# A change to a kernel

A Trainium2 kernel in Tile. Each change is traced through the code before it is run; then its result is given, and at the end why.

## The inputs

From the reference program:

~~~python
D_MODEL = 1024
BATCH = 1
SEQ = 1024
DEPTH = 1
HEAD_DIM = 64
ROPE_THETA = 10000.0
RMS_EPS = 1e-6
NEG_INF = -1e30
Q_BLOCK = 64
A_HEADS = 8
IDX_HEADS = 8
IDX_DIM = 32
DSA_TOPK_MAX = 256
B_HEADS = 8
B_KV_HEADS = 2
B_GROUP = B_HEADS // B_KV_HEADS
CMP_LEN = 32
CMP_STRIDE = 16
CMP_HIDDEN = 128
SLC_LEN = 64
SLC_TOPN = 16
WINDOW = 512
N_GROUPS = 4
EXPERTS_PER_GROUP = 8
N_EXPERTS = N_GROUPS * EXPERTS_PER_GROUP
TOP_K_INNER = 2
D_EXPERT = 256
MOE_BLOCK = 256
IN_SPLITS = (A_HEADS * HEAD_DIM, HEAD_DIM, HEAD_DIM, IDX_HEADS * IDX_DIM, IDX_DIM, IDX_HEADS,
             B_HEADS * HEAD_DIM, 6 * B_KV_HEADS * HEAD_DIM, 3 * B_HEADS, D_MODEL, D_MODEL)
IN_WIDTH = sum(IN_SPLITS)
SPLIT_POINTS = tuple(int(v) for v in np.cumsum(IN_SPLITS)[:-1])
kernel_name = "hybrid_dsa_nsa_hmoe_block"
_drawn_inputs = setup_inputs
def setup_inputs(seed: int = 0) -> dict:
    key = jax.random.key(seed)
    ks = jax.random.split(key, 24)
    def nrm(k, shape, scale):
        return jax.random.normal(k, shape, jnp.float32) * scale
    cmp_in = CMP_LEN * HEAD_DIM
    a_w = A_HEADS * HEAD_DIM
    b_w = B_HEADS * HEAD_DIM
    offs = jax.random.randint(ks[1], (BATCH, 1), 0, 1024, dtype=jnp.int32)
    return {
        "x": nrm(ks[0], (BATCH, SEQ, D_MODEL), 1.0),
        "positions": offs + jnp.arange(SEQ, dtype=jnp.int32)[None, :],
        "norm_mix": 1.0 + nrm(ks[2], (DEPTH, D_MODEL), 0.02),
        "w_in": nrm(ks[3], (DEPTH, D_MODEL, IN_WIDTH), D_MODEL ** -0.5),
        "pe_k": nrm(ks[4], (DEPTH, CMP_LEN, HEAD_DIM), 0.1),
        "w1_k": nrm(ks[5], (DEPTH, cmp_in, CMP_HIDDEN), cmp_in ** -0.5),
        "w2_k": nrm(ks[6], (DEPTH, CMP_HIDDEN, HEAD_DIM), CMP_HIDDEN ** -0.5),
        "pe_v": nrm(ks[7], (DEPTH, CMP_LEN, HEAD_DIM), 0.1),
        "w1_v": nrm(ks[8], (DEPTH, cmp_in, CMP_HIDDEN), cmp_in ** -0.5),
        "w2_v": nrm(ks[9], (DEPTH, CMP_HIDDEN, HEAD_DIM), CMP_HIDDEN ** -0.5),
        "w_br_a": nrm(ks[10], (DEPTH, a_w, D_MODEL), a_w ** -0.5),
        "w_br_b": nrm(ks[11], (DEPTH, b_w, D_MODEL), b_w ** -0.5),
        "w_out": nrm(ks[12], (DEPTH, D_MODEL, D_MODEL), D_MODEL ** -0.5),
        "norm_ffn": 1.0 + nrm(ks[13], (DEPTH, D_MODEL), 0.02),
        "w_group": nrm(ks[14], (DEPTH, D_MODEL, N_GROUPS), D_MODEL ** -0.5),
        "b_group": nrm(ks[15], (DEPTH, N_GROUPS), 0.01),
        "w_expert": nrm(ks[16], (DEPTH, D_MODEL, N_EXPERTS), D_MODEL ** -0.5),
        "b_expert": nrm(ks[17], (DEPTH, N_EXPERTS), 0.01),
        "w_gate_up": nrm(ks[18], (DEPTH, N_EXPERTS, D_MODEL, 2 * D_EXPERT), D_MODEL ** -0.5),
        "w_down": nrm(ks[19], (DEPTH, N_EXPERTS, D_EXPERT, D_MODEL), D_EXPERT ** -0.5),
        "norm_final": 1.0 + nrm(ks[20], (D_MODEL,), 0.02),
    }
def setup_inputs(seed=0):
    import zlib
    import numpy as np
    out = dict(_drawn_inputs(seed))
    spreads = {}
    factors = {'norm_mix': 3.276,
     'pe_k': 5.996,
     'b_group': 64.0,
     'b_expert': 21.233,
     'norm_final': 8.713,
     'pe_v': 5.172,
     'norm_ffn': 4.67}
    for name, (base, spread) in spreads.items():
        noise = np.random.default_rng([zlib.crc32(name.encode()), seed]).standard_normal(out[name].shape)
        drawn = base * np.exp(spread * noise) if base else spread * noise
        out[name] = jnp.asarray(drawn.astype(out[name].dtype))
    for name, factor in factors.items():
        out[name] = (out[name] * factor).astype(out[name].dtype)
    return out
~~~

## The kernel

This version passes the check below. Parts that the changes do not touch are left out, as marked.

~~~python
import math
from contextlib import ExitStack
import numpy as np
import concourse.bass as bass
import concourse.tile as tile
from concourse import mybir
from concourse.masks import make_identity
F32 = mybir.dt.float32
F32R = mybir.dt.float32r
BF = mybir.dt.bfloat16
I32 = mybir.dt.int32
U32 = mybir.dt.uint32
# ... lines 13 to 15 left out
PSUM = bass.MemoryType.PSUM
DRAM = bass.MemoryType.DRAM
P = 128
S = 1024
D = 1024
# ... lines 21 to 64 left out
HALVES = ((slice(0, 64), slice(64, 128)), (slice(64, 128), slice(0, 64)))
# ... lines 66 to 86 left out
def emit(tc, A):
# ... lines 88 to 90 left out
    def mkpool(stack, name, bufs=1, **kw):
# ... lines 92 to 117 left out
    ident = cst.tile([P, P], F32, name="ident")
    make_identity(nc, ident)
    identr = cst.tile([P, P], F32R, name="identr")
    dve.tensor_copy(identr, ident)
    identb = cst.tile([P, P], BF, name="identb")
    dve.tensor_copy(identb, ident)
    def dtap(src, offset, ap):
        return bass.AP(tensor=src.tensor, offset=src.offset + offset, ap=ap)
    pm = ExitStack()
    small = mkpool(pm, "small", side="left")
    vA = small.tile([P, NT, 64], F32, name="vA")
    qiN = small.tile([P, NT, 8, 32], F32, name="qbias")
    gat = small.tile([P, NT, 24], F32, name="gat")
    st1 = small.tile([P, 6], F32, name="st1")
# ... lines 132 to 147 left out
    def load_chunk(cols, eng):
# ... lines 149 to 151 left out
        for k in range(0, KD, 2):
# ... lines 153 to 157 left out
            w = slice(0, W)
            act.activation(hi[:, k:k + 2, w], raw[:, :, w], AF.Copy)
            eng.tensor_tensor(lo[:, k:k + 2, w], raw[:, :, w], f32(hi[:, k:k + 2, w]), op=OP.subtract)
# ... lines 161 to 169 left out
    def prefetch(n=1):
        if not coming and chunks:
            coming.append(load_chunk(*chunks.pop(0)))
            coming.append(0)
            coming.append(None)
# ... lines 175 to 210 left out
    def rope(pl, out, src, t, H, half, eng=(nc.vector, nc.vector)):
        step = 32 // half
        tb = [P, H, 2, half]
        cs = cos[:, t, ::step][:, None, None, :].to_broadcast(tb)
        sn = sin[:, t, ::step][:, None, None, :].to_broadcast(tb)
        a = pl.tile([P, H, 2, half], F32, name=f"ra{H}_{half}", bufs=1)
        b = pl.tile([P, H, 2, half], F32, name=f"rb{H}_{half}", bufs=1)
        eng[0].tensor_tensor(a, src, cs, op=OP.mult)
        eng[1].tensor_tensor(b, src, sn, op=OP.mult)
        (eng + (dve, dve))[2].tensor_tensor(out[:, :, 0], a[:, :, 0], b[:, :, 1], op=OP.subtract)
        (eng + (dve, dve))[3].tensor_tensor(out[:, :, 1], a[:, :, 1], b[:, :, 0], op=OP.add)
    def list_part(pl, t, j, pos_, bufs=2):
# ... lines 223 to 244 left out
    pc = ExitStack()
    cp = mkpool(pc, "cp", side="right", reuse_waits="tile")
    with ExitStack() as pa:
# ... lines 248 to 251 left out
        def load_x(t):
            xt = xp.tile([P, D], F32, name="xt", bufs=NX)
            sp.dma_start(xt, A["x"][0, t * P:(t + 1) * P, :])
            xts.append(xt)
# ... lines 256 to 260 left out
        T2 = [cp.tile([P, 2, S + 1], F32, name=f"T2{j}") for j in range(2)]
        def rope_tables():
# ... lines 263 to 266 left out
            pps = ps1.tile([P, 512], F32, name="tr", bufs=2)
            pe.transpose(pps[:, :NT], posf, ident[:NT, :NT])
# ... lines 269 to 273 left out
            dve.tensor_tensor(ang, pos[:, :, None].to_broadcast([P, NT, 32]),
                              inv[:, None, :].to_broadcast([P, NT, 32]), op=OP.mult)
# ... lines 276 to 293 left out
        for g in ((0,), (1,), (2, 3), (4, 5), (6, 7)):
            xgs = {}
            for t in g:
# ... lines 297 to 300 left out
                xgs[t] = xp.tile([P, D], F32, name="xg", bufs=NXN)
                if t not in DVN:
                    pool.tensor_tensor(xgs[t], xts[t], gmix, op=OP.mult)
            w_ = slice(g[0], g[-1] + 1)
            dve.tensor_scalar(rs[:, w_], ss[:, w_], 1.0 / D, EPS, op0=OP.mult, op1=OP.add)
            rsqrt(rt, rs[:, w_], rs[:, w_], len(g))
            for t in g:
                xg = xgs[t]
                if t in DVN:
                    dve.scalar_tensor_tensor(xg, xts[t], rs[:, t:t + 1], gmix, op0=OP.mult, op1=OP.mult)
                else:
                    dve.tensor_scalar(xg, xg, rs[:, t:t + 1], None, op0=OP.mult)
                tr = ps1.tile([P, 1024], F32, name="s2", bufs=2)
                for k in range(KD):
                    pe.transpose(tr[:, k * P:(k + 1) * P], xg[:, k * P:(k + 1) * P], ident)
                trv = tr.rearrange("p (k n) -> p k n", k=KD)
                step_ = 4 if t < HSP else KD
                for k in range(0, KD, step_):
                    ks_ = slice(k, k + step_)
                    hs = hTh[:, ks_, t * P:(t + 1) * P]
                    act.activation(hs, trv[:, ks_], AF.Copy)
                    dve.tensor_tensor(hTl[:, ks_, t * P:(t + 1) * P], trv[:, ks_], f32(hs), op=OP.subtract)
                ps = project(t, hi, lo, W0)
                act.copy(raw[:, t], ps[:, 256:W0])
                kd = cp.tile([P, 2, 2, 64], F32, name="kvd", bufs=2)
                act.copy(kd.rearrange("p j h d -> p (j h d)"), ps[:, :256])
                def post(t=t, kd=kd):
                    c = t * P
                    at = (slice(1 + c, 1 + c + P), slice(c, c + P))
                    tr = ps1.tile([P, 512], F32, name="tr", bufs=2)
                    for j in range(2):
                        pe.transpose(tr[:, j * P:(j + 1) * P], kd[:, j].rearrange("p a b -> p (a b)"), ident)
                    for h, (r, o) in enumerate(HALVES):
                        act.copy(T2[0][r, h, at[h]], tr[r, :P])
                        act.copy(T2[0][o, h, at[1 - h]], tr[r, :P])
                    for h, (r, o) in enumerate(HALVES):
                        dve.tensor_copy(T2[1][r, h, at[h]], tr[r, P:2 * P])
                        dve.tensor_copy(T2[1][o, h, at[1 - h]], tr[r, P:2 * P])
                late.append(post)
                if t == 3:
                    rope_tables()
    w1 = []
    w1p = mkpool(pc, "w1p", side="left", reuse_waits="tile")
    for j, nm in enumerate(("k", "v")):
        w1.append(w1p.tile([P, 16, P], F32, name=f"w1{nm}"))
        tc.keep_in_program_order(sp.dma_start(w1[j], dtap(A["w1_" + nm], 0, [[P, P], [P * P, 16], [1, P]])))
    w2 = cp.tile([P, 2, 64], F32, name="w2")
    w2d = cp.tile([P, 2, 64], F32, name="w2d")
    pen = cp.tile([16, 2, P], F32, name="pen")
    for j, nm in enumerate(("k", "v")):
        act.dma_start(w2[:, j], A["w2_" + nm][0])
        act.dma_start(pen[:, j], A["pe_" + nm][0].rearrange("(a b) d -> a (b d)", b=2))
    dve.tensor_copy(w2d, w2[:, 0:1, :].to_broadcast([P, 2, 64]))
    kc = small.tile([P, 2, 2, 64], F32R, name="kc")
    vc = small.tile([64, 2, 64], F32, name="vc")
    zs = {}
    onesf = cp.tile([P, 1], F32, name="onesf")
    dve.memset(onesf, 1.0)
    ZE = dve
    def compress_pe(j):
        tr = ps1.tile([P, 512], F32, name="tr", bufs=2)
        pe.transpose(tr[:, :16], pen[:, j], ident[:16, :16])
        peT = cp.tile([P, 16], F32, name="peT", bufs=2)
        dve.tensor_copy(peT, tr[:, :16])
        zw = cp.tile([P, P], F32, name="zw", bufs=2)
        ZE.tensor_scalar(zw, w1[j][:, 0], peT[:, 0:1], None, op0=OP.mult)
        for a in range(1, 16):
            ZE.scalar_tensor_tensor(zw, w1[j][:, a], peT[:, a:a + 1], zw, op0=OP.mult, op1=OP.add)
        zs[j] = zw
    def compress_bias(j):
        zb_ = ps1.tile([P, 512], F32, name="tr", bufs=2)
        pe.matmul(zb_[:, :1], zs[j], onesf, start=True, stop=True)
        zbs = cp.tile([P, 1], F32, name="zbs", bufs=2)
        dve.tensor_copy(zbs, zb_[:, :1])
        zs[j] = zbs
    def compress_in(j):
        zp = ps1.tile([P, 512], F32, name="tr", bufs=2)
        zv = zp[:, :126].rearrange("p (h n) -> p h n", h=2)
        for a in range(16):
            pe.matmul(zv, w1[j][:, a], T2[j][:, :, 1 + 2 * a:1 + 2 * a + 16 * 62 + 1:16], start=a == 0, stop=a == 15)
        z = cp.tile([P, 2, 64], F32, name="z", bufs=2)
        dve.memset(z[:, :, 63:64], 0.0)
        sg = cp.tile([P, 2, 63], F32, name="zsg")
        act.activation(sg, zv, AF.Sigmoid, bias=zs[j])
        dve.scalar_tensor_tensor(z[:, :, :63], zv, zs[j], sg, op0=OP.add, op1=OP.mult)
        zs[j] = z
    def compress_out(j):
        o2 = ps1.tile([P, 512], F32, name="tr", bufs=2)
        z = zs[j]
        if j == 0:
            pe.matmul(o2[:, :P], w2d.rearrange("p a b -> p (a b)"), z.rearrange("p a b -> p (a b)"), start=True, stop=True)
            o2v = o2[:, :P].rearrange("p (h n) -> p h n", h=2)
            act.activation(kc[:, 0], o2v, AF.Copy, scale=0.125)
            dve.scalar_tensor_tensor(kc[:, 1], o2v, 0.125, f32(kc[:, 0]), op0=OP.mult, op1=OP.subtract)
        else:
            for h in range(2):
                pe.matmul(o2[:64, h * 64:h * 64 + 64], z[:, h], w2[:, 1], start=True, stop=True)
            o2v = o2[:64, :P].rearrange("p (h n) -> p h n", h=2)
            act.copy(vc, o2v)
    kA = small.tile([P, 2, S], F32R, name="kA")
    with ExitStack() as pi:
        ip = mkpool(pi, "ip", bufs=2, side="left", reuse_waits="tile")
        hi, lo = next_chunk()
        kraw = ip.tile([P, NT, 32], F32, name="kraw", bufs=1)
        G = 4
        tb = [P, G, 2, 16]
        ra = ip.tile(tb, F32, name="rak", bufs=1)
        rb = ip.tile(tb, F32, name="rbk", bufs=1)
        def keys(g):
            ts_ = slice(g, g + G)
            src = kraw[:, ts_].rearrange("p t (a b) -> p t a b", a=2)
            out = ip.tile(tb, F32, name="qr")
            dve.tensor_tensor(ra, src, cos[:, ts_, None, ::2].to_broadcast(tb), op=OP.mult)
            dve.tensor_tensor(rb, src, sin[:, ts_, None, ::2].to_broadcast(tb), op=OP.mult)
            dve.tensor_tensor(out[:, :, 0], ra[:, :, 0], rb[:, :, 1], op=OP.subtract)
            dve.tensor_tensor(out[:, :, 1], ra[:, :, 1], rb[:, :, 0], op=OP.add)
            ks = ip.tile([P, G, 2, 2, 32], F32R, name="ks")
            kb = out.rearrange("p t a b -> p t (a b)")
            for x in range(2):
                act.activation(ks[:, :, x, 0], kb, AF.Copy)
            for x in range(2):
                dve.tensor_tensor(ks[:, :, x, 1], kb, f32(ks[:, :, x, 0]), op=OP.subtract)
            def turn():
                tr = ps1.tile([P, 512], F32, name="tr", bufs=2)
                for t in range(G):
                    pe.transpose(r32(tr[:, t * P:(t + 1) * P]), ks[:, t].rearrange("p a b c -> p (a b c)"), identr)
                dve.tensor_copy(kist[:, g * P:(g + G) * P], tr)
            return turn
        turns = []
        for t in range(NT):
            ps = project(t, hi, lo, W0)
            act.copy(kraw[:, t], ps[:, 256:W0])
            rope(ip, qiN[:, t].rearrange("p h (a b) -> p h a b", a=2),
                 ps[:, 0:256].rearrange("p (h a b) -> p h a b", h=8, a=2), t, 8, 16)
            if t % G == G - 1:
                turns.append(keys(t - G + 1))
            if t == G + 1:
                late.append(turns[0])
            for j in range(2):
                if 0 <= t - CP0 - j < 2:
                    late.append(lambda t=t, j=j: (compress_pe, compress_bias)[t - CP0 - j](j))
        for j in range(2):
            late.append(lambda j=j: compress_in(j))
        late.append(turns[1])
        for j in range(2):
            late.append(lambda j=j: compress_out(j))
        act.activation(gat, raw[:, :, 8:32], AF.Sigmoid)
        flush()
    pc.close()
    def index_units(ip):
        def split(t):
            r = []
            for g in range(2):
                qs = ip.tile([P, 4, 2, 2, 32], F32R, name="qsi", bufs=2)
                qb_ = qiN[:, t, 4 * g:4 * g + 4, None, :].to_broadcast([P, 4, 2, 32])
                act.activation(qs[:, :, 0], qb_, AF.Copy)
                dve.tensor_tensor(qs[:, :, 1], qb_, f32(qs[:, :, 0]), op=OP.subtract)
                r.append(qs)
            return r
        def trans(qss):
            r = []
            for g, qs in enumerate(qss):
                qT = ip.tile([P, 4, P], F32R, name="qT", bufs=3)
                tr = ps1.tile([P, 512], F32, name="tr", bufs=2)
# ... lines 465 to 467 left out
                r.append(qT)
# ... lines 469 to 505 left out
    with ExitStack() as pk:
# ... lines 507 to 510 left out
        def qstack(srcs, t, c):
            def post():
                n = len(srcs)
                tr = ps1.tile([P, 512], F32, name="tr", bufs=2)
                for j, (_, src) in enumerate(srcs):
                    for p_ in range(2):
                        pe.transpose(tr[:, (2 * j + p_) * P:(2 * j + p_ + 1) * P],
                                     src[:, 2 * p_:2 * p_ + 2].rearrange("p a b -> p (a b)"), ident)
                trv = tr[:, :2 * n * P].rearrange("p (j a q) -> p j a q", j=n, a=2)
                for j, (br, _) in enumerate(srcs):
                    qTs = []
                    for x, (r, o) in enumerate(HALVES):
                        qTs.append(kq.tile([P, 2, P], F32R, name=f"qTs{x}"))
# ... lines 524 to 528 left out
            later[1].append(post)
        def kpost(kr, t):
            tr = ps1.tile([P, 512], F32, name="tr", bufs=2)
            for p_ in range(2):
                pe.transpose(tr[:, p_ * P:(p_ + 1) * P], kr[:, 2 * p_:2 * p_ + 2].rearrange("p a b -> p (a b)"), ident)
            trv = tr[:, :2 * P].rearrange("p (a q) -> p a q", a=2)
            cs = slice(t * P, (t + 1) * P)
# ... lines 536 to 540 left out
        def kapost(ka, t):
            tr = ps1.tile([P, 512], F32, name="tr", bufs=2)
            pe.transpose(tr[:, :P], ka[:, t % 4 - 1:t % 4 + 1].rearrange("p a b -> p (a b)"), ident)
            cs = [slice((t - 1 + x) * P, (t + x) * P) for x in range(2)]
# ... lines 545 to 558 left out
        for br, c0 in ((1, C_QB), (0, C_QA)):
            for c in range(2):
                hi, lo = next_chunk()
                for t in range(NT):
# ... lines 563 to 570 left out
                    if br:
                        srcs.append((2, qn))
# ... lines 573 to 579 left out
        for t in range(NT):
            ps = project(t, hi, lo, 256)
            _, kr = roped(ps, t)
            if t % 4 == 0:
                ka = kq.tile([P, 4, 64], F32, name="ka")
                cs, sn = (x[:, t:t + 4, None].to_broadcast([P, 4, 2, 32]) for x in (cos, sin))
# ... lines 586 to 591 left out
            if t % 2:
                late.append(lambda ka=ka, t=t: kapost(ka, t))
            later[1].append(lambda kr=kr, t=t: kpost(kr, t))
        flush()
    with ExitStack() as pk:
        kq = mkpool(pk, "gq", bufs=2, side="left", reuse_waits="tile")
        bias = small.tile([P, 33 * P], BF, name="qbias")
        tkc = small.tile([P, 3, 6], F32, name="tkc")
        act.dma_start(tkc, A["tk_const"].rearrange("p (a b) -> p a b", a=3))
        with ExitStack() as pt:
            kt = mkpool(pt, "kt", side="left")
# ... lines 603 to 661 left out
            okp = ps1.tile([P, 512], F32, name="tr", bufs=2)
            pe.transpose(okp[:1, :P], okr, ident)
# ... lines 664 to 722 left out
    with ExitStack() as pa:
        ap_ = mkpool(pa, "ap", side="left", reuse_waits="tile")
        ps2 = mkpool(pa, "ps2", space=PSUM, reuse_waits="tile")
# ... lines 726 to 752 left out
        def flat(tr, n):
            ev[0] += 1
            h = ap_.tile([P, 512], F32, name="pth", bufs=NPT)
            return h[:n], (act.copy if EV[ev[0] % len(EV)] else dve.tensor_copy)(h[:n], tr[:n])
        def behind(i, j, sync=False):
            cl = mybir.DependencyClass
            tc.add_manual_dep(i.ins, j.ins.name, mybir.DependencyInfo(cl.Sync if sync else cl.NoSync, mybir.DependencyReason.DATA),
                              reason="side by side")
        row = []
        def av(av, v, pts, first, last):
            a = pe.matmul(av[:64, :], v(0), pts[0][0], start=first, stop=last)
            for j, sync in row:
                if j is not pts[0][1]:
                    behind(a, j, sync)
            b = pe.matmul(av[64:, :], v(1), pts[1][0], start=first, stop=last)
            behind(b, a)
            row[:] = [(b, False)]
        def place(h):
            return h // 4 * 4 + h % 2 * 2 + h % 4 // 2
        def load_q(br, i):
            q = ap_.tile([P, 8, P], F32R, name="q", bufs=4)
            pool.dma_start(q.rearrange("p a b -> p (a b)"), qscr[br, i])
            return q
        def stage(i, q, keys, j0, gate, masked, vidx, avf, first, last, win=False):
            n = (i - j0 + 1) * P
            fold = win and i >= 4 and FOLD
            n_ = n - P if fold else n
            pgs = {}
            st = {}
            def score(h):
                g, hh = divmod(h, 4)
                if hh == 0:
                    st[g] = (ap_.tile([P, 4], F32, name="nm", bufs=4), ap_.tile([P, 4], F32, name="sm_", bufs=4))
                nm, sm_ = st[g]
                kk = keys(h)
                cut = 384 if n == 640 else 512
                s2s = []
                for x in range(2):
                    if n_ > 512 or x == 0:
                        pg = ap_.tile([P, S], F32, name="pg", bufs=NPG)
                    if n > 512 or x == 0:
                        s2 = ps2.tile([P, 1024], F32, name="s2", bufs=2)
                    o_ = 512 * x if n <= 512 else 0
                    p0 = 512 * x if n_ <= 512 else 0
                    pgs[h + x] = pg[:, p0:p0 + n_]
                    s2s.append(s2[:, 512 - cut + o_:])
                cs = [(c, w_) for c, w_ in ((0, min(n, cut)), (cut, n - cut)) if w_ > 0]
                mm = None
                for x in range(2):
                    for c, w_ in cs:
                        mm_, mm = mm, pe.matmul(s2s[x][:, c:c + w_], q()[:, place(h + x)], kk[:, 0, j0 * P + c:j0 * P + c + w_], start=True, stop=False)
                        if mm_:
                            behind(mm, mm_)
                short = n <= 640
                for c, w_ in cs:
                    for x in range(2):
                        r = slice(0, P) if short else slice(64 * x, 64 * x + 64)
                        mm_, mm = mm, pe.matmul(s2s[x][:, c:c + w_], q()[r, place(h + x)], kk[r, 1, j0 * P + c:j0 * P + c + w_], start=False, stop=True)
                        if not short:
                            behind(mm, mm_)
                mask = bias[:, soff[i]:soff[i] + n] if masked else window if win and i >= 4 else causal[:, S - n:]
                if fold:
                    fr = ap_.tile([P, 2, P], F32, name="fr", bufs=1)
                    nf = ap_.tile([P, 2], F32, name="nf", bufs=2)
                    for x in range(2):
                        y = hh + x
                        dve.tensor_tensor_reduce(fr[:, x], s2s[x][:, :P], mask[:, :P], -1.0, 3e38, op0=OP.add, op1=OP.min, accum_out=nf[:, x:x + 1])
                        dve.tensor_tensor_reduce(pgs[h + x], s2s[x][:, P:n], mask[:, P:], -1.0, 3e38, op0=OP.add, op1=OP.min, accum_out=nm[:, y:y + 1])
                        dg = pgs[h + x][:, n_ - P:]
                        dve.tensor_tensor(dg, dg, fr[:, x], op=OP.min)
                    dve.tensor_tensor(nm[:, hh:hh + 2], nm[:, hh:hh + 2], nf, op=OP.min)
                for x in range(2):
                    pg, y = pgs[h + x], hh + x
                    if not fold:
                        dve.tensor_tensor_reduce(pg, s2s[x][:, :n], mask, -1.0, 3e38, op0=OP.add, op1=OP.min, accum_out=nm[:, y:y + 1])
                    act.activation(pg, pg, AF.Exp, bias=nm[:, y:y + 1], scale=-1.0, accum_out=sm_[:, y:y + 1])
                if h % NB == NB - 2:
                    hb = hh - NB + 2
                    dve.reciprocal(sm_[:, hb:hh + 2], sm_[:, hb:hh + 2])
                    for x in range(NB):
                        h_ = h - NB + 2 + x
                        g2 = 1.0 if gate is None else gat[:, i, gate * 8 + h_:gate * 8 + h_ + 1]
                        pool.tensor_scalar(pgs[h_], pgs[h_], sm_[:, hb + x:hb + x + 1], g2, op0=OP.mult, op1=OP.mult)
            def product(j):
                pts = []
                both = fold and j == i
                def transposes():
                    c = n_ - (i - j + 1) * P
                    for g in range(2):
                        tr = ps2.tile([P, 512], F32, name="tr", bufs=3)
                        for hh in range(4):
                            pe.transpose(tr[:, hh * P:(hh + 1) * P], pgs[4 * g + hh][:, c:c + P], ident)
                        if both:
                            for x in range(2):
                                h = ap_.tile([P, 512], F32, name="pth", bufs=NPT)
                                pts.append((h, dve.tensor_tensor(
                                    h.rearrange("p (a q) -> p a q", a=4), tr.rearrange("p (a q) -> p a q", a=4),
                                    parts[:, x:x + 1].to_broadcast([P, 4, P]), op=OP.mult)))
                        else:
                            pts.append(flat(tr, P))
                def matmuls():
                    if both:
                        av(avf(), lambda g: vidx(g, j0), pts[1::2], False, False)
                        av(avf(), lambda g: vidx(g, j), pts[::2], False, last)
                    else:
                        av(avf(), lambda g: vidx(g, j), pts, first and j == j0, last and j == i)
                return transposes, matmuls, pts
            return ([lambda h=h: score(h) for h in range(0, 8, 2)], [product(j) for j in range(j0 + (1 if fold else 0), i + 1)])
        def cmp_stage(i, q, avf):
            bc = [P, 8, 64]
            r = {}
            def score():
                s2 = ps2.tile([P, 1024], F32, name="s2", bufs=2)
                sv = s2.rearrange("p (h x n) -> p h x n", h=8, x=2)
                for h in range(8):
                    pe.matmul(sv[:, h], q()[:, place(h)], kc[:, :, h // 4], start=h % 4 == 0, stop=False, skip_group_check=True)
                for g in range(0, 8, 4):
                    pe.matmul(sv[:, g:g + 4, 0], identb, cmask[:, i:i + 1, :].to_broadcast([P, 4, 64]),
                              start=False, stop=True, skip_group_check=True)
                pc = r["pc"] = ap_.tile([P, 8, 64], F32, name="pc", bufs=2)
                mx = ap_.tile([P, 8], F32, name="mx", bufs=2)
                act.activation(pc, sv[:, :, 1], AF.Copy)
                dve.tensor_tensor(pc, sv[:, :, 0], pc, op=OP.add)
                dve.tensor_reduce(mx, pc, axis=AX.X, op=OP.max)
                CS.tensor_tensor(pc, pc, mx[:, :, None].to_broadcast(bc), op=OP.subtract)
                act.activation(pc, pc, AF.Exp)
                dve.tensor_reduce(mx, pc, axis=AX.X, op=OP.add)
                dve.reciprocal(mx, mx)
                dve.tensor_tensor(mx, mx, gat[:, i, 0:8], op=OP.mult)
                if i == 0:
                    dve.tensor_scalar(mx, mx, vrow, None, op0=OP.mult)
                pool.tensor_tensor(pc, pc, mx[:, :, None].to_broadcast(bc), op=OP.mult)
            pts = []
            def transposes():
                for g in range(2):
                    tr = ps2.tile([P, 512], F32, name="tr", bufs=3)
                    for hh in range(4):
                        pe.transpose(tr[:64, hh * P:(hh + 1) * P], r["pc"][:, 4 * g + hh], ident)
                    pts.append(flat(tr, 64))
            def matmuls():
                av(avf(), lambda g: vc[:, g], pts, True, False)
            return [score], [(transposes, matmuls, pts)]
        class once:
            def __init__(self, f):
                self.f, self.v = f, None
            def __call__(self):
                if self.v is None:
                    self.v = self.f()
                return self.v
        def out(b, i, avf):
            act.activation(oT[b][:, :, i * P:(i + 1) * P], avf().rearrange("p (h q) -> p h q", h=4), AF.Copy)
        stages = []
        for i in ORDER:
            qn, qr, qa = (once(lambda br=br, i=i: load_q(br, i)) for br in (2, 1, 0))
            avB, avA = (once(lambda: ps2.tile([P, 512], F32, name="av", bufs=1)) for _ in range(2))
            s1, t1 = cmp_stage(i, qn, avB)
            s2_, t2 = stage(i, qr, lambda h: kB[h // 4][:, 0], 0, 1, False, lambda g, j: vB[:, j, g, :], avB, False, False)
            stages.append(((qn, qr), s1 + s2_, t1 + t2, None, 0))
            s3, t3 = stage(i, qr, lambda h: kB[h // 4][:, 1], max(0, i - 4), 2, False, lambda g, j: vB[:, j, 2 + g, :], avB,
                           False, True, win=True)
            stages.append(((), s3, t3, lambda i=i, a=avB: out(1, i, a), int(i >= 4 and FOLD)))
            s4, t4 = stage(i, qa, lambda h: kA, 0, None, i >= 2, lambda g, j: vA[:, j, :], avA, True, True)
            stages.append(((qa,), s4, t4, lambda i=i, a=avA: out(0, i, a), 0))
        prev, fin, wide = [], None, 0
        stages.append(((), [], [], None, 0))
        for x, (_, su, tu, f, w_) in enumerate(stages):
            for nx in stages[x:x + 2]:
                for q in nx[0]:
                    q()
            n_ = len(prev) - wide
            groups = [prev[:n_][k:k + 2] for k in range(0, n_, 2)] + [prev[n_:]] * wide
            ns, ng = len(su), len(groups)
            m = max(ns, ng)
            a = b = 0
            for k in range(m):
                group = []
                if (k + 1) * ng // m > b:
                    group = groups[b]
                    b += 1
                for u in group:
                    u[0]()
                while a < (k + 1) * ns // m:
                    su[a]()
                    a += 1
                row[:] = [(p[1], True) for u in group for p in u[2]]
                for u in group:
                    u[1]()
            if fin:
# ... lines 941 to 958 left out
    before = rp.tile([P, P], BF, name="before")
    pool.affine_select(before, onesb, pattern=[[1, P]], compare_op=OP.is_gt, fill=0.0, base=0, channel_multiplier=-1)
# ... lines 961 to 969 left out
    with ExitStack() as pw:
# ... lines 971 to 973 left out
        def load_br(c, bs=(0, 1)):
            r = []
            for b in bs:
                src = A["w_br_a" if b == 0 else "w_br_b"]
                wraw = wb.tile([P, 4, P], F32, name="wraw", bufs=NWR)
                for hf in range(2):
                    dict(sp=sp, act=act, pool=pool)[WBE].dma_start(wraw[64 * hf:64 * hf + 64], dtap(src, 256 * D * hf + P * c, [[D, 64], [64 * D, 4], [1, P]]))
# ... lines 981 to 986 left out
                r.append((wh, wl))
# ... lines 988 to 990 left out
        for n in (1, 0):
            ns = slice(n * 512, (n + 1) * 512)
# ... lines 993 to 1000 left out
        wo1 = mkpool(pmg, "wo1", bufs=2, side="right", reuse_waits="tile")
        wos = []
        def split_places(pl):
            r = [[pl.tile([P, 512], F32R, name=f"wo{n}{k}{x}", bufs=1) for k in range(4) for x in "hl"] for n in range(2)]
            return [[r[n][2 * k:2 * k + 2] for n in range(2)] for k in range(4)]
        def load_wo(pl, whs):
            k = len(wos)
            wraw = wo1.tile([P, D], F32, name="h2T", bufs=NH) if k < 6 else pl.tile([P, D], F32, name="h2", bufs=NH2)
            pool.dma_start(wraw, A["w_out"][0, k * P:(k + 1) * P, :])
            wos.append(whs[k % 4])
            for n in range(2):
                wh, wl = whs[k % 4][n]
                r = wraw[:, n * 512:(n + 1) * 512]
                act.activation(wh, r, AF.Copy)
                dve.tensor_tensor(wl, r, f32(wh), op=OP.subtract)
        whs1 = split_places(wosp)
        for c in range(8):
            if WOC <= c <= WOC + 3:
                load_wo(wo1, whs1)
            if c:
                whl = load_br(c)
            for n in (1, 0):
                ns = slice(n * 512, (n + 1) * 512)
                ts = []
                for b in range(2):
                    wh, wl = whl[b]
                    gt = wb.tile([P, 512], F32, name="gt2", bufs=NGT)
                    dict(sp=sp, act=act, pool=pool)[GE].dma_start(gt, gscr[8 * b + c, :, ns])
                    ps = psm.tile([P, 512], F32, name="ps", bufs=3)
                    for k in range(4):
                        mm3(ps, wh[:, k, :], wl[:, k, :],
                            oTh[b][:, k, ns], oTl[b][:, k, ns], k == 0, k == 3)
                    dve.tensor_tensor(gt, ps, gt, op=OP.mult)
                    ts.append(gt)
                dve.tensor_tensor(ts[0], ts[0], ts[1], op=OP.add)
                for t in range(4):
                    mh, ml = (mT[4 * n + t][x][:, c] for x in range(2))
                    m_ = ts[0][:, t * P:(t + 1) * P]
                    act.activation(mh, m_, AF.Copy)
                    dve.tensor_tensor(ml, m_, f32(mh), op=OP.subtract)
    ew = mkpool(es, "ew", bufs=NCR, side="left", reuse_waits="tile")
    rings = [(ew, "cr")] * NCR + [(ck, "ck")] * 16
    nchunk = [0]
    ahead = []
    lists = psm.tile([P, 2 * NE], F32, name="lists")
    def load_chunk_to(w, e, c, eng=sp):
        if c < 4:
            src = A["w_gate_up"][0, e] if isinstance(e, int) else A["w_gate_up"][0, bass.ds(e, 1)].rearrange("o r n -> (o r) n")
            eng.dma_start(w, src[2 * c * P:(2 * c + 2) * P, :].rearrange("(k p) n -> p k n", p=P))
        else:
            src = A["w_down"][0, e] if isinstance(e, int) else A["w_down"][0, bass.ds(e, 1)].rearrange("o r n -> (o r) n")
            eng.dma_start(w.rearrange("p a n -> p (a n)"), src[(c - 4) * P:(c - 3) * P, :])
        return w
    def load_ahead(n, eng=sp):
        for _ in range(n):
            e, c = divmod(len(ahead), 6)
            if e < NE:
                pl, nm = rings[nchunk[0] % len(rings)]
                nchunk[0] += 1
                ahead.append(load_chunk_to(pl.tile([P, 2, 512], F32, name=nm), e, c, eng))
    with ExitStack() as pw:
        wo = mkpool(pw, "wo", bufs=2, side="right", reuse_waits="tile")
        whs2 = split_places(wo)
        while len(wos) < KD:
            load_wo(wo, whs2)
        wr = wo.tile([P, KD, 64], F32, name="wr", bufs=1)
        pool.memset(wr, 0.0)
        sp.dma_start(wr[:, :, 0:4], A["w_group"][0].rearrange("(k p) g -> p k g", p=P))
        sp.dma_start(wr[:, :, 4:36], A["w_expert"][0].rearrange("(k p) g -> p k g", p=P))
        br = wo.tile([P, 36], F32, name="br", bufs=1)
        sp.dma_start(br[:, 0:4], dtap(A["b_group"], 0, [[0, P], [1, 4]]))
        sp.dma_start(br[:, 4:36], dtap(A["b_expert"], 0, [[0, P], [1, 32]]))
        gffn = wo.tile([P, D], F32, name="gffn", bufs=1)
        sp.dma_start(gffn, dtap(A["norm_ffn"], 0, [[0, P], [1, D]]))
        gT = wo.tile([P, KD, 1], F32, name="gT", bufs=1)
        sp.dma_start(gT, dtap(A["norm_ffn"], 0, [[1, P], [P, KD], [1, 1]]))
        pool.tensor_tensor(wr, wr, gT.to_broadcast([P, KD, 64]), op=OP.mult)
        both = wo.tile([P, 36], F32, name="both", bufs=1)
        pool.tensor_tensor(both, ident[:, 0:36], ident[:, 64:100], op=OP.add)
        def square(t, xt, n):
            if n == 0:
                S1[t] = wo.tile([P, 2], F32, name="s1")
                H2[t] = wo.tile([P, D], F32, name="h2", bufs=NH2)
            ns = slice(n * 512, (n + 1) * 512)
            act.activation(H2[t][:, ns], xt[:, ns], AF.Square, accum_out=S1[t][:, n:n + 1])
        def normed(t, xt):
            ts_ = slice(t * P, (t + 1) * P)
            if t < NT - 1:
                act.dma_start(acc[ts_, :], xt)
            h2, s1 = H2[t], S1[t]
            dve.tensor_tensor(s1[:, 0:1], s1[:, 0:1], s1[:, 1:2], op=OP.add)
            dve.tensor_scalar(s1[:, 0:1], s1[:, 0:1], 1.0 / D, EPS, op0=OP.mult, op1=OP.add)
            r1 = R1[t] = wo.tile([P, 1], F32, name="r1")
            rsqrt(wo, r1, s1[:, 0:1])
            if t < NT - 1:
                dve.scalar_tensor_tensor(h2, xt, r1, gffn, op0=OP.mult, op1=OP.mult)
            else:
# ... lines 1098 to 1102 left out
        def flip_x(t, xt, b):
            if b == 0:
                XT[t] = wo1.tile([P, D], F32, name="h2T", bufs=NH).rearrange("p (k n) -> p k n", k=KD)
            tr = psm.tile([P, 512], F32, name="tr", bufs=2)
            for k in range(4):
                pe.transpose(tr[:, k * P:(k + 1) * P], xt[:, (4 * b + k) * P:(4 * b + k + 1) * P], ident)
# ... lines 1109 to 1156 left out
        def places(t, tt):
# ... lines 1158 to 1162 left out
            for j in range(2):
# ... lines 1164 to 1166 left out
                r.append(list_part(wo, t, j, posn[:, t, j:j + 1]))
# ... lines 1168 to 1184 left out
        for t in range(NT):
            if t == MST and MSE:
                last.enter_context(tc.manual_schedule(engines=MSE))
            ts_ = slice(t * P, (t + 1) * P)
# ... lines 1189 to 1191 left out
            for n in range(2):
                ps = psm.tile([P, 512], F32, name="ps", bufs=3)
                ns = slice(n * 512, (n + 1) * 512)
                for k in range(KD):
                    mm3(ps, mh[:, k], ml[:, k], *wos[k][n], k == 0, k == KD - 1)
                    for f, back, at in WHEN[t == NT - 1]:
                        if at == (n, k) and t >= back:
                            STEPS[f](t - back)
                dve.tensor_tensor(xt[:, ns], ps, xt[:, ns], op=OP.add)
                square(t, xt, n)
            if t == NT - 1:
                step_flip1(t)
            normed(t, xt)
            load_ahead(NCR if t == 0 else 2)
        load_ahead(2)
        for f, back in END:
            STEPS[f](NT - back)
        last.close()
        lsb = make_list(rp, lists, "s")
        cp_ = psm.tile([P, 512], F32, name="pp")
        pe.matmul(cp_[:, :NE], onesb, tsum, start=True, stop=True)
        cmx = rp.tile([P, 1], F32, name="cmx")
        dve.tensor_reduce(cmx, cp_[:, :NE], axis=AX.X, op=OP.max)
        nrf = rp.tile([P, 1], F32, name="nrf")
        nri = rp.tile([P, 1], I32, name="nri")
        dve.tensor_scalar(nrf, cmx, -1.0, 1.0 / P, op0=OP.add, op1=OP.mult)
        dve.tensor_scalar(nrf, nrf, -0.5 + 1.0 / (4 * P), MAGIC, op0=OP.add, op1=OP.add)
        dve.tensor_scalar(nri, nrf, -MAGIC, 0.0, op0=OP.add, op1=OP.max)
    pmg.close()
    with ExitStack() as pf:
        cm = mkpool(pf, "cm", bufs=NCM, side="right", reuse_waits="tile")
        rings.extend([(cm, "cm")] * NCM)
        load_ahead(NCM - NCL)
        ft = mkpool(pf, "ft", bufs=2, side="right", reuse_waits="tile")
        psf = mkpool(pf, "psf", space=PSUM, reuse_waits="tile")
        xgs = []
        for i in range(NXG):
            xg = ft.tile([P, D], F32, name=f"xg{i}", bufs=1)
            pool.memset(xg, 0.0)
            xgs.append(xg)
        def gather(xg, idx):
            pool.indirect_dma_start(out=xg, out_offset=None, in_=h2s[:],
                                    in_offset=bass.IndirectOffsetOnAxis(ap=idx, axis=0),
                                    bounds_check=S - 1, oob_is_err=False)
        def turn(xg):
            xh = ft.tile([P, KD, P], F32R, name="xh")
            xl = ft.tile([P, KD, P], F32R, name="xl")
            for b in range(2):
                tr = psf.tile([P, 512], F32, name="tr", bufs=2)
                for k in range(4):
                    pe.transpose(tr[:, k * P:(k + 1) * P], xg[:, (4 * b + k) * P:(4 * b + k + 1) * P], ident)
                hs = xh[:, 4 * b:4 * b + 4].rearrange("p a b -> p (a b)")
                act.activation(hs, tr, AF.Copy)
                dve.tensor_tensor(xl[:, 4 * b:4 * b + 4].rearrange("p a b -> p (a b)"), tr, f32(hs), op=OP.subtract)
            return xh, xl
        def split(w):
            gh = ft.tile([P, 2, 512], F32R, name="gh", bufs=NGH)
            gl = ft.tile([P, 2, 512], F32R, name="gl", bufs=NGL)
            act.activation(gh, w, AF.Copy)
            dve.tensor_tensor(gl, w, f32(gh), op=OP.subtract)
            return gh, gl
        def up(xT, gu, between=lambda c: None):
            xh, xl = xT
            u = psf.tile([P, 512], F32, name="u", bufs=2)
            for c in range(4):
                gh, gl = gu[c]
                for k in range(2):
                    mm3(u, xh[:, 2 * c + k], xl[:, 2 * c + k], gh[:, k], gl[:, k], c + k == 0, c + k == 4)
                between(c)
            sg = ft.tile([P, 256], F32, name="sg")
            act.activation(sg, u[:, :256], AF.Silu)
            dve.tensor_tensor(sg, sg, u[:, 256:], op=OP.mult)
            return sg
        def flip(sg):
            tr = psf.tile([P, 512], F32, name="at", bufs=2)
            for k in range(2):
                pe.transpose(tr[:, k * P:(k + 1) * P], sg[:, k * P:(k + 1) * P], ident)
            aT = ft.tile([P, 2, P], F32, name="aT")
            act.activation(aT, tr[:, :256].rearrange("p (a b) -> p a b", a=2), AF.Copy)
            return aT
        def down(aT, dn, w):
            y = ft.tile([P, D], F32, name="y", bufs=NY)
            for n in range(2):
                yp = psf.tile([P, 512], F32, name="yp", bufs=2)
                ns = slice(n * 512, (n + 1) * 512)
                for k in range(2):
                    pe.matmul(yp, aT[:, k], dn[k][:, n], start=k == 0, stop=k == 1)
                if n:
                    act.activation(y[:, ns], yp, AF.Copy, scale=w)
                else:
                    dve.tensor_scalar(y[:, ns], yp, w, None, op0=OP.mult)
            return y
        def spread(y, idx):
            pool.indirect_dma_start(out=acc[:], out_offset=bass.IndirectOffsetOnAxis(ap=idx, axis=0),
                                    in_=y, in_offset=None, compute_op=OP.add,
                                    bounds_check=S - 1, oob_is_err=False)
        def rounds():
            xg = xgs[0]
            nr = nc.values_load(nri[0:1, 0:1], min_val=0, max_val=NT - 1)
# ... lines 1291 to 1293 left out
            with tc.For_i(0, nr, 1):
# ... lines 1295 to 1309 left out
                with tc.For_i(0, NE, 1) as e:
                    W = []
                    for c in range(6):
                        w = load_chunk_to(ft.tile([P, 2, 512], F32, name="y", bufs=NY), e, c)
                        W.append(split(w) if c < 4 else w)
# ... lines 1315 to 1324 left out
                    gather(xg, xii)
                    spread(down(flip(up(turn(xg), W[:4])), W[4:], xw), xii)
# ... lines 1327 to 1373 left out
        def keep():
# ... lines 1375 to 1377 left out
            for n in range(2):
                yp = psf.tile([P, 512], F32, name="yp", bufs=2)
                ns = slice(n * 512, (n + 1) * 512)
# ... lines 1381 to 1384 left out
        def finish():
# ... lines 1386 to 1390 left out
            def add(t, xt):
                for n in range(2):
                    ns = slice(n * 512, (n + 1) * 512)
# ... lines 1394 to 1401 left out
        col = [slice(e, e + 1) for e in range(NE)]
# ... lines 1403 to 1435 left out
        for e in range(NE):
            load_ahead(6)
            if e == NE - GF:
                gfin = big("gfin")
                row = io_s = big("iota")
                pool.memset(row, 0.0)
                sp.dma_start(row[0:1, :], dtap(A["norm_final"], 0, [[0, 1], [1, D]]))
                for n in range(2):
                    gp = psf.tile([P, 512], F32, name="at", bufs=2)
                    ns = slice(n * 512, (n + 1) * 512)
                    pe.matmul(gp, ident[:, 0:1].to_broadcast([P, P]), row[:, ns], start=True, stop=True)
# ... lines 1447 to 1459 left out
def kernel(**inputs):
# ... lines 1461 to 1466 left out
    A = {n: nc.dram_tensor(f"in_{n}", a.shape, mybir.dt.from_np(a.dtype), kind="ExternalInput").ap()
         for n, a in arrays.items()}
    A["out"] = nc.dram_tensor("out_0", (1, S, D), F32, kind="ExternalOutput").ap()
# ... lines 1470 to 1473 left out
~~~

## The check

Each version is built for the chip and then run in the instruction-level simulator with its race detector on. The run must end, and the outputs must be finite and agree with the reference within bounds. A version can fail by a data race, a semaphore race, a deadlock, NaN or inf, wrong values, a read of memory that it has not written, or a refusal by the build. The simulator fills memory that was never written with NaN and refuses most reads of bytes that still belong to an earlier tile. Tile gives a tile its slot at its first write; tiles of one tag take their slots in the order in which the code first writes them, while other ready work may be reordered; a deadlock over slots is found when the kernel is built.

## Change 1, to the kernel above

~~~diff
--- before.py
+++ after.py
@@ -352,7 +352,7 @@
         act.dma_start(pen[:, j], A["pe_" + nm][0].rearrange("(a b) d -> a (b d)", b=2))
     dve.tensor_copy(w2d, w2[:, 0:1, :].to_broadcast([P, 2, 64]))
     kc = small.tile([P, 2, 2, 64], F32R, name="kc")
-    vc = small.tile([64, 2, 64], F32, name="vc")
+    vc = small.tile([P, 2, 64], F32, name="vc")
     zs = {}
     onesf = cp.tile([P, 1], F32, name="onesf")
     dve.memset(onesf, 1.0)
@@ -393,9 +393,11 @@
             act.activation(kc[:, 0], o2v, AF.Copy, scale=0.125)
             dve.scalar_tensor_tensor(kc[:, 1], o2v, 0.125, f32(kc[:, 0]), op0=OP.mult, op1=OP.subtract)
         else:
+            zd = cp.tile([P, 2, 2, 64], F32, name="zd")
+            dve.tensor_copy(zd, z[:, :, None, :].to_broadcast([P, 2, 2, 64]))
             for h in range(2):
-                pe.matmul(o2[:64, h * 64:h * 64 + 64], z[:, h], w2[:, 1], start=True, stop=True)
-            o2v = o2[:64, :P].rearrange("p (h n) -> p h n", h=2)
+                pe.matmul(o2[:, h * 64:h * 64 + 64], zd[:, h].rearrange("p a b -> p (a b)"), w2[:, 1], start=True, stop=True)
+            o2v = o2[:, :P].rearrange("p (h n) -> p h n", h=2)
             act.copy(vc, o2v)
     kA = small.tile([P, 2, S], F32R, name="kA")
     with ExitStack() as pi:
@@ -803,7 +805,7 @@
                         mm_, mm = mm, pe.matmul(s2s[x][:, c:c + w_], q()[:, place(h + x)], kk[:, 0, j0 * P + c:j0 * P + c + w_], start=True, stop=False)
                         if mm_:
                             behind(mm, mm_)
-                short = n <= 640
+                short = n <= 768
                 for c, w_ in cs:
                     for x in range(2):
                         r = slice(0, P) if short else slice(64 * x, 64 * x + 64)
@@ -884,13 +886,24 @@
                 pool.tensor_tensor(pc, pc, mx[:, :, None].to_broadcast(bc), op=OP.mult)
             pts = []
             def transposes():
-                for g in range(2):
-                    tr = ps2.tile([P, 512], F32, name="tr", bufs=3)
-                    for hh in range(4):
-                        pe.transpose(tr[:64, hh * P:(hh + 1) * P], r["pc"][:, 4 * g + hh], ident)
-                    pts.append(flat(tr, 64))
+                tr = ps2.tile([P, 512], F32, name="tr", bufs=3)
+                for j in range(4):
+                    pe.transpose(tr[:, j * P:(j + 1) * P], r["pc"][:, 2 * j:2 * j + 2].rearrange("p a b -> p (a b)"), ident)
+                pts.append(flat(tr, P))
             def matmuls():
-                av(avf(), lambda g: vc[:, g], pts, True, False)
+                pt = pts[0][0].rearrange("p (g a q) -> p g a q", g=2, a=2)
+                mm = None
+                for x, g in ((0, 0), (1, 1), (0, 1), (1, 0)):
+                    r_, c_ = slice(64 * x, 64 * x + 64), slice(64 * g, 64 * g + 64)
+                    o = avf()[c_].rearrange("p (a b q) -> p b a q", a=2, b=2)[:, x]
+                    mm_, mm = mm, pe.matmul(o, vc[r_, g], pt[r_, g], start=(x, g) in ((0, 0), (1, 1)), stop=False, skip_group_check=True)
+                    if mm_:
+                        behind(mm, mm_)
+                    else:
+                        for j, sync in row:
+                            if j is not pts[0][1]:
+                                behind(mm, j, sync)
+                row[:] = [(mm, False)]
             return [score], [(transposes, matmuls, pts)]
         class once:
             def __init__(self, f):
~~~

### Trace

1. The diff, hunk by hunk.
   - `vc` goes from `[64, 2, 64]` to `[P, 2, 64]`, still 512 B per partition.
   - `compress_out(1)` gains `zd`, `[P, 2, 2, 64]` F32 in `cp`. Its two matmuls now write `o2[:, h*64:h*64+64]` on 128 partitions.
   - `short` becomes `n <= 768`, which changes the contraction rows of the second score pass.
   - `cmp_stage.transposes` takes one `tr` slot instead of two, with four 128x128 transposes and one `flat`.
   - `cmp_stage.matmuls` replaces `av` by four matmuls of 64 rows into 64-partition halves of the one-bank `av` tile, with their own start flags, order edges and `row`.

2. Does `zd` hold the right bytes before it is read? `z = zs[j]` is the tile from `compress_in(1)`. Its columns 0..62 come from `scalar_tensor_tensor` and column 63 from the memset. `dve.tensor_copy(zd, z[:, :, None, :]...)` writes all 256 elements. `zd[:, h]` flattened is 128 stationary columns, n twice. The output row p is therefore v[p % 64], and `act.copy(vc, o2v)` fills partitions 0..127. The extra 1 KiB lives in `cp` and its last reader is queued before `flush()` and `pc.close()`. The contraction still runs over 128 rows, against `w2[:, 1]`. This closes on the copy that fills every element.

3. Does `short = n <= 768` change a value or a bank? Only n = 768 moves, so i = 5 with j0 = 0. There `cs` = (0, 512), (512, 256), and each x has its own two-bank `s2`. The second pass now takes `r = slice(0, P)`, as it already does at n <= 640, on the same `q` and `kk` tiles. Their writers are partly left out, but the full-row form is already used for i <= 4 on the same `kB` and `kA` layout, and those rows exist for all keys. The lost `behind` edges served the side-by-side row tiles; a full-row matmul follows the previous one in the queue, and data dependencies cover the operands. No uninitialised read appears.

4. Do the transposed layouts agree? `pc[:, 2j:2j+2]` flattened is head 2j on columns 0..63 and head 2j+1 on 64..127. After the transpose, row 64x+n of column block j holds head 2j+x. With `(g a q)`, j = 2g+a, so `pt[64x.., g]` gives heads 4g+2a+x for a = 0, 1. The old column block was hh = 2a+b with b = x, and `rearrange("p (a b q) -> p b a q")[:, x]` selects columns 0..127 and 256..383 for x = 0, and 128..255 and 384..511 for x = 1. Moving is `[64, 2, 128]`, output `[64, 2, 128]`, stationary `[64, 64]`. `tr` is written on all 512 columns before `flat(tr, P)`. Heads and shapes match.

5. Do the start flags keep every partial result? The first matmul, (0,0), starts on partitions 0..63, columns of x = 0. The second, (1,1), starts on 64..127, columns of x = 1. The third, (0,1), has no start and meets clear bits on 64..127 in the x = 0 columns, so it overwrites. The fourth, (1,0), does so on 0..63 in the x = 1 columns. The Trainium skill's PSUM page makes the zero region the bank times the quadrants written, so neither start clears the other half. Afterwards all 512 columns of both halves have bits set, and the later `av(..., False, ...)` calls add. The values are right if the writes land one after another. Whether a group check objects to the later unmarked matmuls is not shown by any printed line.

6. Are the evacuation edges kept? `row[:]` is filled from the group's `pts`, now one entry for this unit. The first of the four is put behind every entry other than its own, whose order comes from reading `pt`. The next unit's first matmul goes behind the fourth. `pts` has one element and only `pts[0]` is indexed. The `once` object gives one `av` tile for all four. Closed by `row[:] = [(mm, False)]`.

7. What separates the four writes in time? The `av` tile is 512 F32, one bank. Row groups and targets in order are:
   - M1: rows 0..63 to partitions 0..63.
   - M2: rows 64..127 to 64..127.
   - M3: rows 0..63 to 64..127.
   - M4: rows 64..127 to 0..63.

   M1 and M2 use disjoint sub-arrays and can run together, in different quadrants. M3 reuses the rows of M1, not those of M2. M2 and M3 both write quadrants 2 and 3 of the same bank from different row tiles.

8. Does anything hold M3 until M2 has drained? The only edge is `behind(mm, mm_)` with default `sync=False`, which makes `cl.NoSync`, an order of issue. The PE skill page puts concurrent row tiles about 4 ns apart at start and says they complete in program order; order of completion does not keep their write periods apart. M2 has 256 moving columns and starts just after M1. When M1 leaves rows 0..63, M3 can enter while M2 is still writing its tail. The columns differ, x = 1 against x = 0, but the PSUM page says that two TensorE writes from different row tiles of one tiling mode into one bank x quadrant collide, and that software has to synchronise them. M3 and M4 are a second pair of row tiles in that bank, in different quadrants, and M4 meets M1's quadrants with M3 between.

9. Would automatic tracking supply the wait? Same-engine pairs on the tensor queue get queue order only, which does not cover different row tiles into one bank. The older 64-row code never met this: with `short` false, its adjacent x = 0 and x = 1 matmuls target two different `s2` tiles, hence different banks, and `av` always contracts over the full row range. The new matmuls put two row tiles in one bank.

10. Does the following `av` add another case? Its `a` contracts over 128 rows into `av[:64]` and needs the sub-arrays M4 is using, so it follows M4. No further pair arises there.

11. Weighing: layout, duplication of `vc`, start flags and edges for evacuation come out right. The fault found is the unsynchronised pair M2/M3 in one bank and the same quadrants, repeated for each i of `ORDER`, from the first compressed stage on. The forecast is a PSUM bank conflict reported by the race detector. What remains uncertain is how strictly that detector treats two matmuls of one queue.

Verdict before the run: it fails with a data race (chance of passing: 30 in 100).

### Result

The version failed with a data race.

~~~text
PsumBankConflict: PSUM bank conflict (core 0): PE WRITE(av_6035) and the earlier PE WRITE(av_6035) both use PSUM bank 7, partitions 64-95, and nothing orders them: the earlier instruction is PE instruction #2755 and engine PE is only synchronized with PE instructions through #2746. PSUM collision: two Tensor Engine matmuls from different row tiles (stationary operands at SBUF partitions 64 and 0, tiling mode 64x64) write the same PSUM bank quadrant (partitions 64-127 and 64-127) without ordering. The PE array runs different row tiles of one tiling mode concurrently; on trn2 this is NRT error 1004 (PSUM_COLLISION) at 4 or more fp32 columns per matmul and silently wrong sums at 1-2 columns.
Prior Instruction I-6037 :  PE Matmult out=[dt.float32@av_6035_set+32896:[[512, 64], [256, 2], [1, 128]]] in=[dt.float32@pth_6004_set+33024:[[512, 64], [1, 256]], dt.float32@vc_733_set+8256:[[128, 64], [1, 64]]] start_tensor_calc=True stop_tensor_calc=False tile_size=(64, 64) tile_position=(64, 64) 
Current Instruction I-6038 :  PE Matmult out=[dt.float32@av_6035_set+32768:[[512, 64], [256, 2], [1, 128]]] in=[dt.float32@pth_6004_set+256:[[512, 64], [1, 256]], dt.float32@vc_733_set+64:[[128, 64], [1, 64]]] start_tensor_calc=False stop_tensor_calc=False tile_size=(64, 64) tile_position=(0, 64) 
~~~

## Trying a fix

Steps 7 and 8 found it: I-6037 is M2, tile (64, 64), and I-6038 is M3, tile (0, 64); both write partitions 64-127 of bank 7. M4 repeats the slip against M1. Pairing heads j and 4 + j gives each row tile its own quadrants.

~~~diff
--- before.py
+++ after.py
@@ -867,6 +867,7 @@
                 s2 = ps2.tile([P, 1024], F32, name="s2", bufs=2)
                 sv = s2.rearrange("p (h x n) -> p h x n", h=8, x=2)
-                for h in range(8):
-                    pe.matmul(sv[:, h], q()[:, place(h)], kc[:, :, h // 4], start=h % 4 == 0, stop=False, skip_group_check=True)
+                for w in range(8):
+                    h = w % 2 * 4 + w // 2
+                    pe.matmul(sv[:, w], q()[:, place(h)], kc[:, :, h // 4], start=w % 4 == 0, stop=False, skip_group_check=True)
                 for g in range(0, 8, 4):
                     pe.matmul(sv[:, g:g + 4, 0], identb, cmask[:, i:i + 1, :].to_broadcast([P, 4, 64]),
@@ -881,5 +882,6 @@
                 dve.tensor_reduce(mx, pc, axis=AX.X, op=OP.add)
                 dve.reciprocal(mx, mx)
-                dve.tensor_tensor(mx, mx, gat[:, i, 0:8], op=OP.mult)
+                mv = mx.rearrange("p (a g) -> p a g", g=2)
+                dve.tensor_tensor(mv, mv, gat[:, i, 0:8].rearrange("p (g a) -> p a g", g=2), op=OP.mult)
                 if i == 0:
                     dve.tensor_scalar(mx, mx, vrow, None, op0=OP.mult)
@@ -890,19 +892,9 @@
                 for j in range(4):
                     pe.transpose(tr[:, j * P:(j + 1) * P], r["pc"][:, 2 * j:2 * j + 2].rearrange("p a b -> p (a b)"), ident)
-                pts.append(flat(tr, P))
+                pt, ins = flat(tr, P)
+                for g in range(2):
+                    pts.append((pt[64 * g:64 * g + 64], ins))
             def matmuls():
-                pt = pts[0][0].rearrange("p (g a q) -> p g a q", g=2, a=2)
-                mm = None
-                for x, g in ((0, 0), (1, 1), (0, 1), (1, 0)):
-                    r_, c_ = slice(64 * x, 64 * x + 64), slice(64 * g, 64 * g + 64)
-                    o = avf()[c_].rearrange("p (a b q) -> p b a q", a=2, b=2)[:, x]
-                    mm_, mm = mm, pe.matmul(o, vc[r_, g], pt[r_, g], start=(x, g) in ((0, 0), (1, 1)), stop=False, skip_group_check=True)
-                    if mm_:
-                        behind(mm, mm_)
-                    else:
-                        for j, sync in row:
-                            if j is not pts[0][1]:
-                                behind(mm, j, sync)
-                row[:] = [(mm, False)]
+                av(avf(), lambda g: vc[64 * g:64 * g + 64, g], pts, True, False)
             return [score], [(transposes, matmuls, pts)]
         class once:
~~~

Position w now holds head w % 2 * 4 + w // 2, so each transpose puts group 0 on rows 0-63 and group 1 on rows 64-127. Two 512-column matmuls replace four, and their row tiles write disjoint quadrants. Masks are equal for all heads, and the gate is read in the new order. No tile grows. The remaining risks are the permuted view of gat and a second fault, such as one behind the change to short. Chance of passing: 85 in 100.

The patched version passed the check.

The run confirms the cure for the flagged pair; the patched version was not run on a chip. Two row tiles stay, each with its own quadrants, so no wait is needed between them. M4 against M1 was never reported, but that pair is gone too. The check asked for no further mending, though `vc` keeps copies that are no longer read. The hunk on `short` passed only together with the rest.

## Why change 1 failed

The deciding rule is on the Trainium skill's PSUM page: different row tiles of one tiling mode may not write one bank x quadrant at the same time, disjoint columns included, and software must order them. Before the change both compressed matmuls contracted over rows 0..63, a single row tile, into disjoint partition halves, so the NoSync `behind(b, a)` sufficed. A chip could meet the collision too: each of the four matmuls writes 256 fp32 columns per partition, and the page gives error 1004 from 4 columns up. A vendor guide quoted there words the limit on row tiles by whole bank; the collision measured there, and the one the detector reported, is per bank x quadrant, and the patch relies on that, since its two row tiles still share the bank.

The trace in hindsight. The forecast was right, and step 8 decided it. Step 9 has one false statement, "`av` always contracts over the full row range": in the passing kernel the compressed stage passes `flat(tr, 64)` and a 64-partition `vc`, so it contracts over rows 0..63. Step 3 rested partly on left-out writers of `q` and `kk`; the patched version keeps `n <= 768` and passes, which bears it out for these inputs. The first run settles the doubt in step 11 about the detector. Step 8 notes that M4 meets M1's quadrants but does not call that pair a collision, and step 11 counts only M2/M3.

To carry over. When a full-row or single-row-tile matmul is split into smaller row tiles, list row tile, bank and output quadrants for each matmul, and check that any two matmuls from different row tiles of one tiling mode that share a bank quadrant have a real wait between them, since a NoSync edge gives only issue order; or choose the layout so that each row tile has its own quadrants.
